# A change to a kernel

A Trainium2 kernel in raw Bass. Each change is traced through the code before it is run; then its result is given, and at the end why.

## The inputs

From the reference program:

~~~python
D_MODEL = 1024
BATCH = 1
SEQ = 1024
DEPTH = 2
N_MIXERS = 2
N_HEADS = 8
HEAD_DIM = 64
V_DIM = 2 * HEAD_DIM
Q_BLOCK = 128
ROPE_THETA = 10000.0
CONV_WIDTH = 3
D_FF = 2816
RMS_EPS = 1e-5
N_ATTN_LAYERS = (DEPTH + N_MIXERS - 1) // N_MIXERS
N_CONV_LAYERS = (DEPTH + N_MIXERS - 2) // N_MIXERS
kernel_name = 'hybrid_diffattn_shortconv_encoder'
_drawn_inputs = setup_inputs
def setup_inputs(seed: int = 0) -> dict:
    key = jax.random.key(seed)
    ks = jax.random.split(key, 24)
    def nrm(k, shape, scale):
        return jax.random.normal(k, shape, dtype=jnp.float32) * scale
    NA, NC, L = N_ATTN_LAYERS, N_CONV_LAYERS, DEPTH
    x = nrm(ks[0], (BATCH, SEQ, D_MODEL), 1.0)
    positions = jnp.broadcast_to(jnp.arange(SEQ, dtype=jnp.int32), (BATCH, SEQ))
    return {
        'x': x,
        'positions': positions,
        'attn_norm_g': 1.0 + nrm(ks[1], (NA, D_MODEL), 0.02),
        'attn_w_qkv': nrm(ks[2], (NA, D_MODEL, 3 * D_MODEL), D_MODEL ** -0.5),
        'attn_lambda_q1': nrm(ks[3], (NA, HEAD_DIM), 0.1),
        'attn_lambda_k1': nrm(ks[4], (NA, HEAD_DIM), 0.1),
        'attn_lambda_q2': nrm(ks[5], (NA, HEAD_DIM), 0.1),
        'attn_lambda_k2': nrm(ks[6], (NA, HEAD_DIM), 0.1),
        'attn_subln_g': 1.0 + nrm(ks[7], (NA, V_DIM), 0.02),
        'attn_w_o': nrm(ks[8], (NA, D_MODEL, D_MODEL), D_MODEL ** -0.5),
        'conv_norm_g': 1.0 + nrm(ks[9], (NC, D_MODEL), 0.02),
        'conv_w_in': nrm(ks[10], (NC, D_MODEL, 3 * D_MODEL), D_MODEL ** -0.5),
        'conv_w': nrm(ks[11], (NC, CONV_WIDTH, D_MODEL), CONV_WIDTH ** -0.5),
        'conv_w_out': nrm(ks[12], (NC, D_MODEL, D_MODEL), D_MODEL ** -0.5),
        'ffn_norm_g': 1.0 + nrm(ks[13], (L, D_MODEL), 0.02),
        'ffn_w_up': nrm(ks[14], (L, D_MODEL, 2 * D_FF), D_MODEL ** -0.5),
        'ffn_conv_w': nrm(ks[15], (L, CONV_WIDTH, 2 * D_FF), CONV_WIDTH ** -0.5),
        'ffn_conv_b': nrm(ks[16], (L, 2 * D_FF), 0.02),
        'ffn_w_down': nrm(ks[17], (L, D_FF, D_MODEL), D_FF ** -0.5),
        'final_norm_g': 1.0 + nrm(ks[18], (D_MODEL,), 0.02),
    }
def setup_inputs(seed=0):
    import zlib
    import numpy as np
    out = dict(_drawn_inputs(seed))
    spreads = {}
    factors = {'attn_lambda_q2': 35.789,
     'attn_subln_g': 2.86,
     'conv_norm_g': 2.721,
     'ffn_norm_g': 2.842,
     'ffn_conv_b': 2.929,
     'final_norm_g': 8.422}
    for name, (base, spread) in spreads.items():
        noise = np.random.default_rng([zlib.crc32(name.encode()), seed]).standard_normal(out[name].shape)
        drawn = base * np.exp(spread * noise) if base else spread * noise
        out[name] = __import__('jax').numpy.asarray(drawn.astype(out[name].dtype))
    for name, factor in factors.items():
        out[name] = (out[name] * factor).astype(out[name].dtype)
    return out
~~~

## The kernel

This version passes the check below. Parts that the changes do not touch are left out, as marked.

~~~python
from contextlib import ExitStack
import numpy as np
import concourse.bass as bass
from concourse import mybir
F32 = mybir.dt.float32
F32R = mybir.dt.float32r
I32 = mybir.dt.int32
ALU = mybir.AluOpType
ACT = mybir.ActivationFunctionType
AX_X = mybir.AxisListType.X
P = 128
D = 1024
S = 1024
KT = D // P
HALF = 512
DFF = 2816
FT = DFF // P
HEADS = 8
HD = 64
# ... lines 20 to 24 left out
SCALE = HD ** -0.5
# ... lines 26 to 35 left out
T_QKV = 0
T_WO = T_QKV + 3 * HEADS
# ... lines 38 to 45 left out
KP = KT // 2
DMA_SCRATCH = 1024
def wait(eng, sem, value):
    if isinstance(value, int) and value <= 0:
        return
    eng.wait_ge(sem, value)
def build(nc, x_in, positions, weights, ups, params_in, consts_in, lams_in, out):
    ctx = ExitStack()
    with ctx:
        def sb(name, shape, dt=F32, stack=ctx):
# ... lines 56 to 64 stand in the diff
        con = sb("con", [P, N_CONST])
        ones = sb("ones", [P, P])
        lam = sb("lam", [P, 8])
# ... lines 68 to 71 left out
        K = 1024
        XR = (nc.sbuf_base + 63) // 64 * 64
        AR = XR + 32 * K
        ER = AR + 168 * K
        def at(name, shape, where, dt=F32):
            return nc.alloc_sbuf_tensor_at(name, shape, dt, offset=where)
        X = at("X", [P, KT, S], XR)
        XGh = at("XGh", [P, KT, S], AR, F32R)
        XGl = at("XGl", [P, KT, S], AR + 32 * K, F32R)
        cu = at("cu", [P, S + 2], AR + 64 * K)
# ... lines 82 to 87 stand in the diff
        Wraw = [at(f"Wraw{t}", [P, 1024], ER + 8 * K * t + 4 * K) for t in range(2)]
        XB = [at(f"XB{t}", [P, 2, 7, HALF], AR + 28 * K * t, F32R) for t in range(KP)]
        XBf = [at(f"XBf{t}", [P, 2, 7, HALF], AR + 28 * K * t) for t in range(KP)]
        U1 = [at(f"U1_{t}", [P, 2, 4, HALF], AR + w * K, F32R) for t, w in enumerate((152, 112))]
        U1f = [at(f"U1f_{t}", [P, 2, 4, HALF], AR + w * K) for t, w in enumerate((152, 112))]
        U2 = [at(f"U2_{t}", [P, 2, 3, HALF], AR + w * K, F32R) for t, w in enumerate((140, 128))]
        U2f = [at(f"U2f_{t}", [P, 2, 3, HALF], AR + w * K) for t, w in enumerate((140, 128))]
        rawg = at("rawg", [P, S + 2], XR + 4 * K)
        rawv = at("rawv", [P, S + 2], XR + 4 * K + 4160)
        Tg = at("Tg", [P, S], XR + 4 * K + 8320)
        Tv = at("Tv", [P, S], XR + 8 * K + 8320)
        sP1, sP5, sU2 = (at(f"sP{t}", [P, HALF], XR + 12 * K + 8320 + 2 * K * t) for t in range(3))
        FR = at("FR", [P, S], XR + 28 * K)
        S4f = at("S4f", [P, HALF], ER + 16 * K)
        h_at = [144, 152, 160] + [8 * t for t in range(18)] + [144]
        Hs = [at(f"H{t}", [P, 2, S], AR + w * K, F32R) for t, w in enumerate(h_at)]
# ... lines 104 to 124 stand in the diff
        ot3 = sq[:, 0:1, 6 * P:8 * P]
        dg = cu[:, 0:QT * P]
        lams = cu[:, 0:4 * HD]
        def slot(s):
            return PS[:, s * 1024:(s + 1) * 1024]
        def gcol(norm, kt):
            return par[:, C_NORM + norm * KT + kt:C_NORM + norm * KT + kt + 1]
        w_in = [sem("w_in0"), sem("w_in1")]
        w_hi, w_lo, tile_done = sem("w_hi"), sem("w_lo"), sem("tile_done")
        x_in_sem = [sem(f"x_in{k}") for k in range(KT)]
# ... lines 135 to 141 stand in the diff
        N = [dict(x=sem(f"n{n}_x_final"), hi=sem(f"n{n}_hi"), lo=sem(f"n{n}_lo"), sq=sem(f"n{n}_sq"),
                  used=sem(f"n{n}_sq_used")) for n in range(5)]
        sum_done, sum_read, r_made, first_s3 = sem("norm_sum"), sem("norm_sum_read"), sem("norm_r"), sem("first_s3")
# ... lines 145 to 155 stand in the diff
        inv_done, co_done, a_done, t_done = sem("inverse_done"), sem("coef_done"), sem("a_done"), sem("t_done")
        ah_made, al_made = sem("ah_made"), sem("al_made")
        s0sq_done, dg_done = sem("s0sq_done"), sem("dg_done")
        pv_half = sem("pv_half")
        pv_done, o_copied, o_sq, ss_done = sem("pv_done"), sem("o_copied"), sem("o_squared"), sem("ss_done")
        ln_done, z_done, o_scaled = sem("ln_done"), sem("z_done"), sem("o_scaled")
        yh_made, yl_made = sem("yh_made"), sem("yl_made")
        c_free, cu_made, ct_mid, ct_made = sem("conv_mm_free"), sem("cu_made"), sem("ct_mid"), sem("ct_made")
        cy_made, cyh, cyl, c_pad = sem("cy_made"), sem("cyh_made"), sem("cyl_made"), sem("conv_pad")
        F = {k: sem(f"ffn_{k}") for k in ("a0", "a1", "b0", "b1", "sums", "hi", "lo", "mm", "out", "ev", "rn", "mid",
# ... lines 166 to 170 left out
        def load_tile(eng, n, s, cols=1024):
            wait(eng, tile_done, n - 1)
            eng.dma_start(Wraw[s][:, 0:cols], weights[bass.ds(n, 1), :, 0:cols].rearrange("a p n -> p (a n)")
                          ).then_inc(w_in[s], 16)
        def split_hi(act, n_half, s, cols=1024):
            act.wait_ge(w_in[s], 16 * (n_half + 1))
            act.activation(Wst[s][:, 0, 0:cols], Wraw[s][:, 0:cols], ACT.Copy).then_inc(w_hi, 1)
        def split_lo(pool, n, s, cols=1024):
            pool.wait_ge(w_hi, n + 1)
            pool.tensor_tensor(Wst[s][:, 1, 0:cols], Wraw[s][:, 0:cols], Wst[s][:, 0, 0:cols].bitcast(F32), ALU.subtract
                               ).then_inc(w_lo, 1)
# ... lines 182 to 187 left out
        def products(pe, ps, wh, wl, mh, ml, first, last):
            for w, m, begin in ((wh, mh, first), (wh, ml, False), (wl, mh, False)):
                for h in range(2):
                    ins = pe.matmul(ps[:, h * HALF:(h + 1) * HALF], w, m[:, h * HALF:(h + 1) * HALF],
                                    start=begin, stop=last and w is wl)
            return ins
        def full_job(pe, n, s, ps_slot, mh, ml, ready=None):
            pe.wait_ge(w_lo, n + 1)
            for kt in range(KT):
# ... lines 197 to 200 left out
                ins = products(pe, slot(ps_slot), Wst[s][:, 0, c], Wst[s][:, 1, c], mh[:, kt, :], ml[:, kt, :],
                               kt == 0, kt == KT - 1)
            ins.then_inc(tile_done, 1)
        def square_sum(pe, n):
            src = X[:, 0, :] if n in (1, 3) else acc[:, :]
            pe.wait_ge(N[n]["used"], KT - 1)
            for h in range(2):
                ins = pe.matmul(slot(3)[:, h * HALF:(h + 1) * HALF], ones[:, :], src[:, h * HALF:(h + 1) * HALF],
# ... lines 209 to 218 left out
        def norm_square(act, n, kt):
            x_ready(act, n, kt)
            wait(act, N[n]["used"], kt - 2)
            dst = acc[:, :] if kt == 0 else sq[:, kt % 2, :]
# ... lines 223 to 236 left out
        def norm_factor(act, n):
            act.preload_act_table_set("natural_log_exp_and_others")
            act.wait_ge(sum_done, n + 1)
            dst = FR if n in (1, 3) else R
# ... lines 241 to 273 left out
        def _(sp):
            sp.dma_start(X[:, 0, :], x_in[0]).then_inc(x_in_sem[0], 16)
# ... lines 276 to 279 left out
            for kt in range(1, KT):
                sp.dma_start(X[:, kt, :], x_in[kt]).then_inc(x_in_sem[kt], 16)
            load_tile(sp, 1, 1)
            sp.wait_ge(N[0]["lo"], KT)
            sp.wait_ge(N[0]["sq"], KT)
# ... lines 285 to 346 stand in the diff
            def up_a(l, p):
                f, s = F, p % 2
                sp.dma_start(U1f[s][:, 1, 0:4:3, :], ups[l * FT + p, :, 0:2, :]).then_inc(f[f"a{s}"], 16)
# ... lines 350 to 352 left out
            def dense(l, base, n):
                for kt in range(KT):
                    load_tile(sp, base + kt + 2, kt % 2, down_cols(base + kt + 2))
                    sp.wait_ge(N[n]["x"], kt + 1)
                    sp.dma_start(x_dram[kt], X[:, kt, :]).then_inc(x_st[kt], 16)
# ... lines 358 to 413 left out
            for kt in range(KT):
                sp.wait_ge(final_out, kt + 1)
                sp.dma_start(out[kt], X[:, kt, :]).then_inc(stored, 16)
            sp.wait_ge(stored, 16 * KT)
        @block.tensor
# ... lines 419 to 425 stand in the diff
            def qkv_pair(pair, first):
                for a in range(2):
                    h = pair * 2 + a
                    n = pair * 6 + a * 3
                    wait(pe, v_out, h)
                    full_job(pe, n, a, 0, XGh, XGl, (N[0]["hi"], N[0]["lo"]) if first and a == 0 else None)
                    wait(pe, rot_read, 2 * h - 1)
                    full_job(pe, n + 1, (a + 1) % 2, 1, XGh, XGl)
                    if first and a == 0:
                        square_sum(pe, 0)
                    wait(pe, rot_read, 2 * h)
                    full_job(pe, n + 2, a, 2, XGh, XGl)
# ... lines 438 to 441 left out
            pe.wait_ge(small_in, 48)
            qkv_pair(0, True)
            with pe.Fori(1, HEADS // 2) as pair:
# ... lines 445 to 460 stand in the diff
                wait(pe, al_made, i)
# ... lines 462 to 479 stand in the diff
                pe.wait_ge(dg_done, 2 * u + 2)
                wait(pe, ln_done, u)
                pe.matmul(slot(3)[:, HALF:HALF + 2 * P], ones[:, :], osq, start=True, stop=False)
                for t in range(2):
                    b = 2 * quarter + t
                    ins = pe.matmul(slot(3)[:, HALF + t * P:HALF + (t + 1) * P], ones[:, :],
                                    dg[:, b * P:(b + 1) * P], start=False, stop=t == 1)
                ins.then_inc(ss_done, 1)
            def dense_ahead(a, kts):
                pe.wait_ge(w_lo, T_WO + a + 1)
                pe.wait_ge(e_done, 2 * HEADS * QT)
                for kt in kts:
# ... lines 492 to 494 left out
                    ins = products(pe, slot(a), Wst[a][:, 0, c], Wst[a][:, 1, c], Yh[:, kt, :], Yl[:, kt, :],
                                   kt == 0, kt == KT - 1)
                if kt == KT - 1:
                    ins.then_inc(tile_done, 1)
            def step(h, ii, first=False, tail=False, parity=0):
                i = h * QT + ii
                if not tail:
# ... lines 502 to 516 stand in the diff
            pe.wait_ge(rot_read, 2 * HEADS - 1)
            run_steps(pe, step, 12)
            def dense(d, base):
                def one_of(n):
                    wait(pe, N[1 + 2 * d]["x"], n - 1)
                    full_job(pe, n + base, n % 2, n % 2, Yh, Yl, (cyh, cyl) if n == 0 else None)
# ... lines 523 to 536 left out
            def up_product(p, o, kps):
                role = (0, 2, 0, 1, 0, 2, 0)[o]
                ps = bank(p, role)
                for kp in kps:
                    wh, wl = up_weight(p, o, kp)
                    bh, bl = XB[kp][:, 0, o, :], XB[kp][:, 1, o, :]
                    begin = kp == 0 and o in (O_A11, O_S1, O_A12)
                    pe.matmul(ps, wh, bh, start=begin, stop=False, skip_group_check=True)
                    pe.matmul(ps, wh, bl, start=False, stop=False, skip_group_check=True)
                    ins = pe.matmul(ps, wl, bh, start=False, stop=kp == KP - 1, skip_group_check=True)
                return ins
            def ffn(l, base, n):
# ... lines 549 to 590 left out
                def down(j, tiles, first, last):
# ... lines 592 to 594 left out
                    for t in tiles:
# ... lines 596 to 598 left out
                        ins = products(pe, down_slot(j), Wst[s][:, 0, k], Wst[s][:, 1, k],
# ... lines 600 to 636 left out
        def _(act):
# ... lines 638 to 647 left out
                norm_square(act, 0, kt)
            def qkv_pair(pair, first):
                for a in range(2):
# ... lines 651 to 656 stand in the diff
                        if first and c == 1:
                            act.wait_ge(tab, 10)
                            act.activation(sin_r, sin_r, ACT.Sin).then_inc(sin_done, 1)
# ... lines 660 to 699 stand in the diff
                    q = (ii - 2) % QT
                    act.wait_ge(t_done, i - 1)
                    if q % 2 == 0:
                        wait(act, pv_done, h * 4 + (ii - 2) // 2 - 1)
                    act.activation(Ah[q // 2 % 2][:, :, q % 2 * P:(q % 2 + 1) * P],
                                   slot(2).rearrange("p (t n) -> p t n", n=P), ACT.Copy).then_inc(ah_made, 1)
                if not tail:
                    act.wait_ge(nb_done, 2 * i + 1)
                    wait(act, a_done, i - 1)
                    act.activation(P0[ii % 2], slot(0), ACT.Exp, bias=nb[:, 2 * (ii % 2):2 * (ii % 2) + 1],
                                   scale=-1.0, accum_out=rsum[:, 0, ii:ii + 1]).then_inc(e_done, 1)
                    act.wait_ge(nb_done, 2 * i + 2)
                    wait(act, t_done, i - 3)
                    act.activation(P1[ii % 4], slot(1), ACT.Exp, bias=nb[:, 2 * (ii % 2) + 1:2 * (ii % 2) + 2],
                                   scale=-1.0, accum_out=rsum[:, 1, ii:ii + 1]).then_inc(e_done, 1)
                if on(ii - 6, first, tail):
                    u = h * 4 + (ii - 6) // 2
                    act.wait_ge(ss_done, u + 1)
                    act.activation(z, slot(3)[:, HALF:HALF + 2 * P], ACT.Ln, scale=1.0 / VD).then_inc(ln_done, 1)
                    act.wait_ge(ln_done, u + 1)
                    act.activation(z, z, ACT.Exp, scale=-0.5).then_inc(z_done, 1)
                if on(ii - 5, first, tail):
                    u = h * 4 + (ii - 5) // 2
                    act.wait_ge(pv_done, u + 1)
                    wait(act, o_scaled, u)
                    act.activation(osb, slot(3)[:, 0:2 * P], ACT.Copy, scale=lam[:, 5:6]).then_inc(o_copied, 1)
                    wait(act, ss_done, u)
                    act.activation(osq, slot(3)[:, 0:2 * P], ACT.Square).then_inc(o_sq, 1)
                if on(ii - 8, first, tail):
                    u, uq = h * 4 + (ii - 8) // 2, (ii - 8) // 2
# ... lines 730 to 745 stand in the diff
                g, i = G[l], kt // 2
                act.wait_ge(N[n]["x"], kt + 1)
                if kt >= 6:
                    act.wait_ge(tile_done, (T_WO, T_COUT)[l] + KT)
                dst = XBf[i][:, 1, 0:5:4, :] if kt % 2 == 0 else XBf[i][:, 1, 3:6:2, :]
                act.activation(dst, X[:, kt, :].rearrange("p (a n) -> p a n", a=2), ACT.Copy, scale=gcol(n, kt)
# ... lines 752 to 754 left out
                if kt % 2 == 0:
                    act.wait_ge(g["t"], 5 * i + 2)
                    act.activation(XB[i][:, 0, 0:2, :], XBf[i][:, 1, 0:2, :], ACT.Copy).then_inc(N[n]["hi"], 1)
                else:
                    act.wait_ge(g["t"], 5 * i + 5)
                    act.activation(XB[i][:, 0, 2:7, :], XBf[i][:, 1, 2:7, :], ACT.Copy).then_inc(N[n]["hi"], 1)
            def square_in_place(n, kt):
                act.wait_ge(x_st[kt], 16 if n == 1 else 32)
                act.activation(X[:, kt, :], X[:, kt, :], ACT.Square).then_inc(N[n]["sq"], 1)
# ... lines 764 to 793 left out
            def ffn(l, base, n):
# ... lines 795 to 799 left out
                def middle(p, kind):
                    act.wait_ge(f["rn"], nth(l, "rn", 2 * p + kind + 1))
                    wait(act, f["h"], nth(l, "h", p))
                    src = rawg if kind == 0 else rawv
                    act.activation(conv_ps(kind), src[:, 1:S + 1], ACT.Identity, bias=ffn_col(l, p, kind, 3),
                                   scale=ffn_col(l, p, kind, 1)).then_inc(f["mid"], 1)
# ... lines 806 to 867 left out
        def _(dve):
# ... lines 869 to 903 left out
            dve.wait_ge(r_made, 0 + 1)
            value_out(0)
            dve.wait_ge(sin_done, 2)
            dve.wait_ge(lam_exp, 1)
            dve.scalar_tensor_tensor(out=lam[:, 4:5], in0=lam[:, 3:4], scalar=-LAMBDA_INIT, in1=lam[:, 2:3],
                                     op0=ALU.add, op1=ALU.subtract).then_inc(lam_done, 1)
# ... lines 910 to 916 stand in the diff
                for q in range(4):
                    o, i = slice(32 * q, 32 * q + 32), slice(32 * (q ^ 1), 32 * (q ^ 1) + 32)
                    ins = dve.tensor_tensor(rot_b[o], slot(ps_slot)[i], sin_r[o], ALU.mult)
# ... lines 920 to 945 stand in the diff
                b = 2 * (ii % 2) + c
                dve.wait_ge(s_done, 2 * i + c + 1)
                dve.tensor_reduce(nb[:, b:b + 1], slot(c), axis=AX_X, op=ALU.min).then_inc(nb_done, 1)
            def step(h, ii, first=False, tail=False, parity=0):
                i = h * QT + ii
                if not tail:
                    minimum(i, ii, 0)
                if lagged(ii - 1, first, tail):
                    dve.wait_ge(e_done, 2 * i)
                    wait(dve, co_done, 2 * i - 2)
# ... lines 956 to 963 left out
                if lagged(ii - 2, first, tail):
                    q = (ii - 2) % QT
                    cols = slice(q % 2 * P, (q % 2 + 1) * P)
# ... lines 967 to 976 stand in the diff
                dve.tensor_tensor(X[:, kt, :], ps, X[:, kt, :], ALU.add).then_inc(N[norm]["x"], 1)
                if norm < 4 and kt:
# ... lines 979 to 981 left out
            def operands(l, n, kt):
# ... lines 983 to 985 left out
                def lo(a, b, count):
                    dve.wait_ge(N[n]["hi"], count)
                    dve.tensor_tensor(XB[i][:, 1, a:b, :], XBf[i][:, 1, a:b, :], XB[i][:, 0, a:b, :].bitcast(F32),
                                      ALU.subtract).then_inc(N[n]["lo"], 1)
                dve.wait_ge(g["cp"], kt + 1)
                if kt % 2 == 0:
                    for j in (O_T2, O_T1):
                        dve.tensor_tensor(o(j), o(O_T3), o(O_B11), ALU.subtract).then_inc(g["t"], 1)
# ... lines 994 to 1012 left out
            def ffn(l, base, n):
                f = F
                dve.wait_ge(N[n]["used"], KT - 1)
                for t in (rawg, rawv):
                    dve.memset(t[:, 0:1], 0.0)
                    ins = dve.memset(t[:, S + 1:S + 2], 0.0)
# ... lines 1019 to 1101 left out
            def conv_tile(ft):
# ... lines 1103 to 1117 left out
                dve.tensor_tensor(c_t, slot(2), R[:, :], ALU.mult).then_inc(c_free, 1)
# ... lines 1119 to 1121 left out
                dve.tensor_tensor(Yl[:, bass.ds(ft, 1), :], sq[:, 0:1, :], Yh[:, bass.ds(ft, 1), :].bitcast(F32),
                                  ALU.subtract).then_inc(cyl, 1)
# ... lines 1124 to 1129 left out
            dve.wait_ge(r_made, 4 + 1)
            for kt in range(KT):
                dve.scalar_tensor_tensor(out=X[:, kt, :], in0=X[:, kt, :], scalar=gcol(4, kt), in1=R[:, :],
                                         op0=ALU.mult, op1=ALU.mult).then_inc(final_out, 1)
        @block.gpsimd
# ... lines 1135 to 1155 stand in the diff
                if lagged(ii - 1, first, tail):
                    q = (ii - 1) % QT
                    pool.wait_ge(inv_done, i)
                    pool.tensor_tensor(coef[:, 1:2], coef[:, 0:1], lam[:, 4:5], ALU.mult).then_inc(co_done, 1)
                    pool.wait_ge(co_done, 2 * i - 1)
                    wait(pool, a_done, i - 1)
                    pool.tensor_tensor(coef[:, 3:4], coef[:, 1:2], rsum[:, 0, q:q + 1], ALU.mult).then_inc(co_done, 1)
                    wait(pool, dg_done, i - 1)
# ... lines 1164 to 1166 left out
                    wait(pool, ss_done, h * 4 + (ii - 9) // 2 + 2)
                    pool.tensor_tensor(dg[:, q * P:(q + 1) * P], con[:, C_EPSI:C_EPSI + P],
                                       coef[:, 2:3].to_broadcast([P, P]), ALU.mult).then_inc(dg_done, 1)
                if on(ii - 9, first, tail):
                    u, uq = h * 4 + (ii - 9) // 2, (ii - 9) // 2
                    dst = bass.ds(h + uq // 4, 1), slice(uq % 4 * 2 * P, (uq % 4 + 1) * 2 * P)
                    pool.wait_ge(yh_made, u + 1)
                    pool.tensor_tensor(Yl[:, dst[0], dst[1]], ot3, Yh[:, dst[0], dst[1]].bitcast(F32), ALU.subtract
                                       ).then_inc(yl_made, 1)
                if on(ii - 7, first, tail):
                    u = h * 4 + (ii - 7) // 2
# ... lines 1178 to 1189 stand in the diff
                if part == 0:
                    pool.wait_ge(f[f"b{s}"], nth(l, "b", 16 * (p // 2 + 1)))
                    pool.tensor_tensor(U1f[s][:, 1, O_S1, :], U2f[s][:, 1, 1, :], U2f[s][:, 1, 2, :], ALU.add
# ... lines 1193 to 1195 left out
                    pool.tensor_tensor(U1f[s][:, 1, O_S2, :], U1f[s][:, 1, O_S1, :], U1f[s][:, 1, O_A11, :], ALU.subtract
# ... lines 1197 to 1266 left out
def _down_tiles(w):
    out = np.zeros((len(CHUNKS), KT, P, D), np.float32)
    for c, (f0, f1) in enumerate(CHUNKS):
        part = w[f0 * P:f1 * P].reshape(f1 - f0, P, KT, P).transpose(2, 1, 0, 3)
# ... lines 1271 to 1275 left out
def kernel(x, positions, attn_norm_g, attn_w_qkv, attn_lambda_q1, attn_lambda_k1, attn_lambda_q2, attn_lambda_k2,
# ... lines 1277 to 1301 left out
    ins = {
# ... lines 1303 to 1309 left out
        args.append(nc.dram_tensor(name, v.shape, mybir.dt.from_np(v.dtype), kind="ExternalInput").ap())
# ... lines 1311 to 1314 left out
~~~

## The check

Each version is built for the chip and then run in the instruction-level simulator with its race detector on. The run must end, and the outputs must be finite and agree with the reference within bounds. A version can fail by a data race, a semaphore race, a deadlock, NaN or inf, wrong values, a read of memory that it has not written, or a refusal by the build. The simulator fills memory that was never written with NaN and refuses most reads of bytes that still belong to an earlier tile.

## Change 1, to the kernel above

~~~diff
--- before.py
+++ after.py
@@ -56,9 +56,9 @@
             return stack.enter_context(nc.sbuf_tensor(name, shape, dt))
         def sem(name):
             return ctx.enter_context(nc.semaphore(name))
-        q_dram = nc.dram_tensor("q_scratch", (HEADS, P, S), F32, kind="Internal").ap()
-        k_dram = nc.dram_tensor("k_scratch", (HEADS, P, S), F32, kind="Internal").ap()
-        v_dram = nc.dram_tensor("v_scratch", (HEADS, P, S), F32, kind="Internal").ap()
+        q_dram = [nc.dram_tensor(f"q{w}_scratch", (HEADS, P, S), F32, kind="Internal").ap() for w in ("h", "l")]
+        k_dram = [nc.dram_tensor(f"k{w}_scratch", (HEADS, P, S), F32, kind="Internal").ap() for w in ("h", "l")]
+        v_dram = [nc.dram_tensor(f"v{w}_scratch", (HEADS, P, S), F32, kind="Internal").ap() for w in ("h", "l")]
         x_dram = nc.dram_tensor("x_scratch", (KT, P, S), F32, kind="Internal").ap()
         h_dram = nc.dram_tensor("h_scratch", (FT, P, S), F32, kind="Internal").ap()
         par = sb("par", [P, N_PARAM])
@@ -82,6 +82,11 @@
         R = at("R", [P, S], AR + 80 * K)
         Yh = at("Yh", [P, KT, S], AR + 84 * K, F32R)
         Yl = at("Yl", [P, KT, S], AR + 116 * K, F32R)
+        Xr = at("Xr", [P, 4, S], XR + 16 * K, F32R)
+        Xf = at("Xf", [P, 4, S], XR + 16 * K)
+        Gf = at("Gf", [P, KT, S], AR)
+        Yhf = at("Yhf", [P, KT, S], AR + 84 * K)
+        Ylf = at("Ylf", [P, KT, S], AR + 116 * K)
         sq = at("sq", [P, 2, S], AR + 152 * K)
         acc = at("acc", [P, S], AR + 160 * K)
         Wst = [at(f"Wst{t}", [P, 2, 1024], ER + 8 * K * t, F32R) for t in range(2)]
@@ -104,21 +109,24 @@
         Hf = [at(f"Hf{t}", [P, S], AR + w * K + 4 * K) for t, w in enumerate(h_at)]
         PS = ctx.enter_context(nc.psum_tensor("PS", [P, 4096], F32))
         ident = con[:, C_IDENT:C_IDENT + P]
-        cos_r, sin_r, rot_a, rot_b, q_res, k_res, v_res, vt_res = (X[:, t, :] for t in range(KT))
+        cos_r, sin_r, rot_a, rot_b, q_res, k_res, v_res = (X[:, t, :] for t in range(KT - 1))
+        q_hl, k_hl, v_hl = ([Yh[:, t, :], Yl[:, t, :]] for t in range(3))
         P0 = [X[:, 0, :], X[:, 1, :]]
         P1 = [X[:, 2, :], X[:, 3, :], R[:, :], sq[:, 1, :]]
-        land = [X[:, 4 + r, :] for r in range(4)] + [acc[:, :]]
-        Kh = [[Yh[:, 6 + c, :] for c in range(2)], [XGh[:, c, :] for c in range(2)]]
-        Kl = [[Yl[:, 6 + c, :] for c in range(2)], [XGh[:, 2 + c, :] for c in range(2)]]
-        Q_later, Q_first = [XGh[:, 4, :], XGh[:, 5, :]], [Yh[:, 5, :], Yl[:, 5, :]]
-        V = [XGh[:, 6, :], XGh[:, 7, :]]
-        land_first = [sq[:, 0, :], sq[:, 1, :]]
+        def head_tiles(g, x, yh, yl):
+            k = [[[yh[:, 6 + c, :] for c in range(2)], [yl[:, 6 + c, :] for c in range(2)]],
+                 [[g[:, c, :] for c in range(2)], [g[:, 2 + c, :] for c in range(2)]]]
+            q = [[x[:, 0, :], x[:, 1, :]], [g[:, 4, :], g[:, 5, :]], [yh[:, 5, :], yl[:, 5, :]]]
+            v = [[x[:, 2, :], x[:, 3, :]], [g[:, 6, :], g[:, 7, :]]]
+            return k, q, v
+        KK, QQ, VV = head_tiles(XGh, Xr, Yh, Yl)
+        KKf, QQf, VVf = head_tiles(Gf, Xf, Yhf, Ylf)
         def is_first(h):
             return isinstance(h, int) and h == 0
         def is_last(h):
             return isinstance(h, int) and h == HEADS - 1
-        def Q_of(h):
-            return Q_first if is_first(h) else Q_later
+        def q_set(h, parity):
+            return 2 if is_first(h) else parity
         Ah = [XGl[:, 2 * b:2 * b + 2, :].rearrange("p a (t n) -> p (a t) n", n=2 * P) for b in range(2)]
         Al = [XGl[:, 4 + 2 * b:6 + 2 * b, :].rearrange("p a (t n) -> p (a t) n", n=2 * P) for b in range(2)]
         osq, osb, z, ot = (sq[:, 0, t * 2 * P:(t + 1) * 2 * P] for t in range(4))
@@ -135,7 +143,6 @@
         x_again = [sem(f"x_again{k}") for k in range(2)]
         x_st = [sem(f"x_stored{k}") for k in range(KT)]
         h_in = [sem(f"h_in{k}") for k in range(8)]
-        first_in = [sem("k_first"), sem("q_first"), sem("v_first")]
         small_in, ones_set, pos_in = sem("small_in"), sem("ones_set"), sem("pos_in")
         lam_ch = sem("lam_ch")
         stored = sem("stored")
@@ -145,11 +152,11 @@
         G = [dict(cp=sem(f"g{l}_copied"), t=sem(f"g{l}_t_made")) for l in range(2)]
         final_out = sem("final_out")
         v_out, rot_read, rot_sum = sem("v_out"), sem("rot_read"), sem("rot_sum")
-        vt_done, vt_out, q_out, k_out = sem("vt_done"), sem("vt_out"), sem("q_out"), sem("k_out")
+        vt_done, q_out, k_out = sem("vt_done"), sem("q_out"), sem("k_out")
         q_st, k_st, v_st = sem("q_stored"), sem("k_stored"), sem("v_stored")
         tab, sin_done = sem("rotary_tables"), sem("sin_done")
         lam_sum, lam_exp, lam_done = sem("lam_sum"), sem("lam_exp"), sem("lam_done")
-        land_in = [sem(f"landed{r}") for r in range(5)]
+        k_in, q_in, v_in = sem("k_landed"), sem("q_landed"), sem("v_landed")
         kh_made, kl_made, qh_made, ql_made = sem("kh_made"), sem("kl_made"), sem("qh_made"), sem("ql_made")
         vh_made, vl_made = sem("vh_made"), sem("vl_made")
         s_done, nb_done, e_done = sem("s_done"), sem("nb_done"), sem("e_done")
@@ -285,62 +292,67 @@
             sp.dma_start(rot_a.bitcast(I32), positions.partition_broadcast(P)).then_inc(pos_in, 16)
             def whole(dram, h):
                 return dram[bass.ds(h, 1)].rearrange("a p n -> p (a n)")
-            def load_part(dst, dram, h, c, landed):
-                for half in range(2):
-                    sp.dma_start(dst[half * HD:(half + 1) * HD, :],
-                                 dram[bass.ds(h, 1), c * HD:(c + 1) * HD, :].rearrange("a p n -> p (a n)")
-                                 ).then_inc(landed, 16)
+            def load_rows(dst, half, dram, h, c, landed):
+                sp.dma_start(dst[half * HD:(half + 1) * HD, :],
+                             dram[bass.ds(h, 1), c * HD:(c + 1) * HD, :].rearrange("a p n -> p (a n)")
+                             ).then_inc(landed, 16)
+            def load_k(h, parity):
+                for c in range(2):
+                    for w in range(2):
+                        for half in range(2):
+                            load_rows(KKf[parity][w][c], half, k_dram[w], h, c, k_in)
+            def load_q(h, qs):
+                for c in range(2):
+                    for w in range(2):
+                        load_rows(QQf[qs][c], w, q_dram[w], h, c, q_in)
+            def load_v(h, parity):
+                for w in range(2):
+                    sp.dma_start(VVf[parity][w], whole(v_dram[w], h)).then_inc(v_in, 16)
             def qkv_head(h, a):
                 n = h * 3
                 load_tile(sp, n + 2, a % 2)
                 load_tile(sp, n + 3, (a + 1) % 2)
-                sp.wait_ge(q_out, h + 1)
-                sp.dma_start(whole(q_dram, h), q_res).then_inc(q_st, 16)
+                sp.wait_ge(ql_made, h + 1)
+                for w in range(2):
+                    sp.dma_start(whole(q_dram[w], h), q_hl[w].bitcast(F32)).then_inc(q_st, 16)
                 load_tile(sp, n + 4, a % 2)
-                sp.wait_ge(vt_out, h + 1)
-                sp.dma_start(whole(v_dram, h), vt_res).then_inc(v_st, 16)
-                sp.wait_ge(k_out, h + 1)
-                sp.dma_start(whole(k_dram, h), k_res).then_inc(k_st, 16)
+                sp.wait_ge(vl_made, h + 1)
+                for w in range(2):
+                    sp.dma_start(whole(v_dram[w], h), v_hl[w].bitcast(F32)).then_inc(v_st, 16)
+                sp.wait_ge(kl_made, h + 1)
+                for w in range(2):
+                    sp.dma_start(whole(k_dram[w], h), k_hl[w].bitcast(F32)).then_inc(k_st, 16)
             for a in range(2):
                 qkv_head(a, a)
-            sp.wait_ge(r_made, 0 + 1)
-            sp.wait_ge(k_st, 16)
-            for c in range(2):
-                load_part(land_first[c], k_dram, 0, c, first_in[0])
-            sp.wait_ge(v_st, 16)
-            sp.dma_start(land[4], whole(v_dram, 0)).then_inc(first_in[2], 16)
-            for a in range(2):
-                qkv_head(2 + a, a)
-            sp.wait_ge(kl_made, 2)
-            sp.wait_ge(q_st, 16)
-            for c in range(2):
-                load_part(land_first[c], q_dram, 0, c, first_in[1])
-            with sp.Fori(2, HEADS // 2) as pair:
+            sp.wait_ge(k_st, 32)
+            load_k(0, 0)
+            sp.wait_ge(q_st, 32)
+            load_q(0, 2)
+            with sp.Fori(1, HEADS // 2) as pair:
                 for a in range(2):
                     qkv_head(pair * 2 + a, a)
-            sp.wait_ge(k_st, 16 * HEADS)
-            sp.wait_ge(q_st, 16 * HEADS)
-            sp.wait_ge(v_st, 16 * HEADS)
-            def load_k(h):
-                for c in range(2):
-                    sp.wait_ge(kl_made, 2 * h + c - 1)
-                    load_part(land[c], k_dram, h, c, land_in[c])
-            def load_q(h):
-                for c in range(2):
-                    sp.wait_ge(ql_made, 4 * h + c - 1)
-                    load_part(land[2 + c], q_dram, h, c, land_in[2 + c])
-            def load_v(h):
-                sp.wait_ge(vl_made, 2 * h)
-                sp.dma_start(land[4], whole(v_dram, h)).then_inc(land_in[4], 16)
-            load_k(1)
-            load_q(1)
-            load_v(1)
-            with sp.Fori(2, HEADS) as h:
-                load_k(h)
-                load_q(h)
-                load_v(h)
-            sp.wait_ge(kl_made, 2 * HEADS)
-            sp.wait_ge(ql_made, 4 * HEADS)
+            sp.wait_ge(k_st, 32 * HEADS)
+            sp.wait_ge(q_st, 32 * HEADS)
+            sp.wait_ge(v_st, 32 * HEADS)
+            def load_head(h, parity, first=False):
+                if not first:
+                    sp.wait_ge(s_done, 16 * (h - 1))
+                sp.wait_ge(k_in, 128 * h)
+                load_k(h, parity)
+                sp.wait_ge(q_in, 64 * h)
+                load_q(h, parity)
+                if not first:
+                    sp.wait_ge(pv_done, 4 * (h - 1))
+                sp.wait_ge(v_in, 32 * h)
+                load_v(h, parity)
+            sp.wait_ge(vt_done, HEADS)
+            load_v(0, 0)
+            sp.wait_ge(tile_done, T_WO)
+            load_head(1, 1, True)
+            for h in range(2, HEADS):
+                load_head(h, h % 2)
+            sp.wait_ge(s_done, 16 * (HEADS - 1))
+            sp.wait_ge(pv_done, 4 * (HEADS - 1))
             sp.dma_start(X[:, 4:8, :], x_in[4:8].rearrange("k p n -> p k n")).then_inc(x_again[1], 16)
             sp.wait_ge(t_done, HEADS * QT)
             sp.dma_start(X[:, 0:4, :], x_in[0:4].rearrange("k p n -> p k n")).then_inc(x_again[0], 16)
@@ -419,7 +431,7 @@
         def _(pe):
             def v_transpose(h):
                 pe.wait_ge(v_out, h + 1)
-                wait(pe, vt_out, h)
+                wait(pe, vl_made, h)
                 for t in range(KT):
                     ins = pe.transpose(slot(3)[:, t * P:(t + 1) * P], v_res[:, t * P:(t + 1) * P], ident)
                 ins.then_inc(vt_done, 1)
@@ -445,16 +457,15 @@
                 qkv_pair(pair, False)
             def scores(h, i, q, parity):
                 for c in range(2):
-                    if q == 0:
-                        pe.wait_ge(kl_made, 2 * h + c + 1)
-                    if q % 4 == 0:
-                        pe.wait_ge(ql_made, 4 * h + q // 2 + c + 1)
+                    if q == 0 and c == 0:
+                        pe.wait_ge(k_in, 128 * (h + 1))
+                        pe.wait_ge(q_in, 64 * (h + 1))
                     wait(pe, e_done, 2 * i + c - 1)
                     for half in range(2):
                         cols = slice(half * HALF, (half + 1) * HALF)
-                        qs = Q_of(h)[c][:, q * P:(q + 1) * P]
-                        pe.matmul(slot(c)[:, cols], qs, Kh[parity][c][:, cols], start=True, stop=False)
-                        ins = pe.matmul(slot(c)[:, cols], qs, Kl[parity][c][:, cols], start=False, stop=True)
+                        qs = QQ[q_set(h, parity)][c][:, q * P:(q + 1) * P]
+                        pe.matmul(slot(c)[:, cols], qs, KK[parity][0][c][:, cols], start=True, stop=False)
+                        ins = pe.matmul(slot(c)[:, cols], qs, KK[parity][1][c][:, cols], start=False, stop=True)
                     ins.then_inc(s_done, 1)
             def transposes(i, q):
                 pe.wait_ge(a_done, i + 1)
@@ -462,18 +473,18 @@
                 for t in range(KT):
                     ins = pe.transpose(slot(2)[:, t * P:(t + 1) * P], P1[q % 4][:, t * P:(t + 1) * P], ident)
                 ins.then_inc(t_done, 1)
-            def values(h, u, quarter, part):
+            def values(h, u, quarter, part, parity):
                 b = quarter % 2
                 if part == 0:
                     pe.wait_ge(al_made, 2 * u + 2)
                     wait(pe, o_sq, u)
-                if quarter == 0:
-                    pe.wait_ge(vl_made, 2 * h + part + 1)
+                if quarter == 0 and part == 0:
+                    pe.wait_ge(v_in, 32 * (h + 1))
                 for t in range(4 * part, 4 * part + 4):
                     c = slice(t * P, (t + 1) * P)
                     for w, m in ((0, Ah[b]), (0, Al[b]), (1, Ah[b])):
                         first, last = t == 0 and w == 0 and m is Ah[b], t == KT - 1 and w == 1
-                        ins = pe.matmul(slot(3)[:, 0:2 * P], V[w][:, c], m[:, t, :], start=first, stop=last)
+                        ins = pe.matmul(slot(3)[:, 0:2 * P], VV[parity][w][:, c], m[:, t, :], start=first, stop=last)
                 ins.then_inc((pv_half, pv_done)[part], 1)
             def subln_sum(u, quarter):
                 pe.wait_ge(o_sq, u + 1)
@@ -502,15 +513,15 @@
                     scores(h, i, ii, parity)
                 if first and ii == 2:
                     pe.wait_ge(rot_read, 2 * HEADS)
-                    pe.wait_ge(vt_out, HEADS)
+                    pe.wait_ge(vl_made, HEADS)
                 if lagged(ii - 2, first, tail):
                     transposes(i - 2, (ii - 2) % QT)
                 if on(ii - 6, first, tail):
                     subln_sum(h * 4 + (ii - 6) // 2, (ii - 6) // 2 % 4)
                 if on(ii - 4, first, tail):
-                    values(h, h * 4 + (ii - 4) // 2, (ii - 4) // 2 % 4, 0)
+                    values(h, h * 4 + (ii - 4) // 2, (ii - 4) // 2 % 4, 0, parity if ii >= 4 else 1 - parity)
                 if on(ii - 5, first, tail):
-                    values(h, h * 4 + (ii - 5) // 2, (ii - 5) // 2 % 4, 1)
+                    values(h, h * 4 + (ii - 5) // 2, (ii - 5) // 2 % 4, 1, parity if ii >= 5 else 1 - parity)
                 if tail:
                     dense_ahead(*((0, (0, 1)), (0, (2, 3)), (0, (4, 5, 6)), (1, (0, 1, 2)), (1, (3, 4, 5, 6)))[ii - QT])
             pe.wait_ge(v_out, HEADS)
@@ -651,6 +662,13 @@
                     h = pair * 2 + a
                     for j in range(3):
                         c = 3 * a + j
+                        if j == 2:
+                            act.wait_ge(q_out, h + 1)
+                            wait(act, q_st, h * 32)
+                            act.activation(q_hl[0], q_res, ACT.Copy, scale=-SCALE).then_inc(qh_made, 1)
+                            act.wait_ge(vt_done, h + 1)
+                            wait(act, v_st, h * 32)
+                            act.activation(v_hl[0], slot(3), ACT.Copy).then_inc(vh_made, 1)
                         split_hi(act, pair * 3 + (c + 2) // 2, c % 2)
                         if first and c == 0:
                             norm_factor(act, 0)
@@ -660,40 +678,12 @@
                             act.activation(cos_r, cos_r, ACT.Sin).then_inc(sin_done, 1)
                             act.wait_ge(lam_sum, 4)
                             act.activation(lam[:, 2:4], lam[:, 0:2], ACT.Exp).then_inc(lam_exp, 1)
-                        if j == 2:
-                            act.wait_ge(vt_done, h + 1)
-                            wait(act, v_st, h * 16)
-                            act.activation(vt_res, slot(3), ACT.Copy).then_inc(vt_out, 1)
+                    act.wait_ge(k_out, h + 1)
+                    wait(act, k_st, h * 32)
+                    act.activation(k_hl[0], k_res, ACT.Copy).then_inc(kh_made, 1)
             for pair in range(HEADS // 2):
                 qkv_pair(pair, pair == 0)
-                if pair == 1:
-                    for c in range(2):
-                        act.wait_ge(first_in[0], 64)
-                        act.activation(Kh[0][c], land_first[c], ACT.Copy).then_inc(kh_made, 1)
-                if pair == 2:
-                    act.wait_ge(first_in[1], 64)
-                    for part in range(2):
-                        for c in range(2):
-                            cols = slice(part * HALF, (part + 1) * HALF)
-                            act.activation(Q_first[c][:, cols], land_first[c][:, cols], ACT.Copy, scale=-SCALE
-                                           ).then_inc(qh_made, 1)
             act.preload_act_table_set("natural_log_exp_and_others")
-            def k_hi(h, parity, c):
-                if not (isinstance(h, int) and h == 1):
-                    act.wait_ge(s_done, 16 * (h - 1))
-                act.wait_ge(land_in[c], 32 * h)
-                act.activation(Kh[parity][c], land[c], ACT.Copy).then_inc(kh_made, 1)
-            def q_hi(h, c, part):
-                cols = slice(part * HALF, (part + 1) * HALF)
-                if not (isinstance(h, int) and h == 1):
-                    act.wait_ge(s_done, 16 * h + c + 8 * part - 9)
-                act.wait_ge(land_in[2 + c], 32 * h)
-                act.activation(Q_later[c][:, cols], land[2 + c][:, cols], ACT.Copy, scale=-SCALE).then_inc(qh_made, 1)
-            def v_hi(h, part):
-                cols = slice(part * HALF, (part + 1) * HALF)
-                wait(act, (pv_half, pv_done)[part], 4 * h)
-                act.wait_ge(*((first_in[2], 16) if is_first(h) else (land_in[4], 16 * h)))
-                act.activation(V[0][:, cols], land[4][:, cols], ACT.Copy).then_inc(vh_made, 1)
             def step(h, ii, first=False, tail=False, parity=0):
                 i = h * QT + ii
                 if lagged(ii - 2, first, tail):
@@ -730,16 +720,6 @@
                     act.wait_ge(o_scaled, u + 1)
                     act.activation(Yh[:, bass.ds(h + uq // 4, 1), uq % 4 * 2 * P:(uq % 4 + 1) * 2 * P], ot3, ACT.Copy
                                    ).then_inc(yh_made, 1)
-                if tail:
-                    return
-                if ii in (3, 4):
-                    v_hi(h, ii - 3)
-                if ii in (0, 1) and not first:
-                    q_hi(h, ii, 1)
-                if ii in (1, 2) and not is_last(h):
-                    k_hi(h + 1, 1 - parity, ii - 1)
-                if ii in (4, 5) and not is_last(h):
-                    q_hi(h + 1, ii - 4, 0)
             act.wait_ge(lam_done, 2)
             run_steps(act, step, 14)
             def spread(l, n, kt, between=None):
@@ -910,7 +890,7 @@
             tabled(11, dve.tensor_tensor(cos_r, cos_r, R[:, :], ALU.mult))
             tabled(12, dve.scalar_tensor_tensor(out=sin_r, in0=sin_r, scalar=con[:, C_SIGN:C_SIGN + 1], in1=R[:, :],
                                                 op0=ALU.mult, op1=ALU.mult))
-            def rotate(n_done, n_rot, ps_slot, res, out_sem, h, st_sem, before, count):
+            def rotate(n_done, n_rot, ps_slot, res, out_sem, before, count):
                 dve.wait_ge(tile_done, n_done)
                 wait(dve, before, count)
                 dve.tensor_tensor(rot_a, slot(ps_slot), cos_r, ALU.mult).then_inc(rot_sum, 1)
@@ -920,26 +900,21 @@
                 ins.then_inc(rot_read, 1)
                 dve.wait_ge(rot_sum, n_rot)
                 dve.wait_ge(rot_read, n_rot)
-                wait(dve, st_sem, h * 16)
                 dve.tensor_tensor(res, rot_a, rot_b, ALU.add).then_inc(out_sem, 1)
             def qkv_head(h):
                 if not is_first(h):
                     value_out(h)
-                rotate(3 * h + 2, 2 * h + 1, 1, q_res, q_out, h, q_st, k_out, h)
-                rotate(3 * h + 3, 2 * h + 2, 2, k_res, k_out, h, k_st, q_out, h + 1)
-            def q_lo(h, c, part, src):
-                up, cols = slice(HD, P), slice(part * HALF, (part + 1) * HALF)
-                dve.wait_ge(qh_made, 4 * h + 2 * part + c + 1)
-                dst = Q_of(h)[c][up, cols]
-                dve.scalar_tensor_tensor(out=dst, in0=src[c][up, cols], scalar=-SCALE, in1=dst.bitcast(F32),
+                rotate(3 * h + 2, 2 * h + 1, 1, q_res, q_out, kl_made, h)
+                dve.wait_ge(qh_made, h + 1)
+                dve.scalar_tensor_tensor(out=q_hl[1], in0=q_res, scalar=-SCALE, in1=q_hl[0].bitcast(F32),
                                          op0=ALU.mult, op1=ALU.subtract).then_inc(ql_made, 1)
+                rotate(3 * h + 3, 2 * h + 2, 2, k_res, k_out, ql_made, h + 1)
+                dve.wait_ge(vh_made, h + 1)
+                dve.tensor_tensor(v_hl[1], slot(3), v_hl[0].bitcast(F32), ALU.subtract).then_inc(vl_made, 1)
+                dve.wait_ge(kh_made, h + 1)
+                dve.tensor_tensor(k_hl[1], k_res, k_hl[0].bitcast(F32), ALU.subtract).then_inc(kl_made, 1)
             qkv_head(0)
-            with dve.Fori(1, 6) as h:
-                qkv_head(h)
-            for part in range(2):
-                for c in range(2):
-                    q_lo(0, c, part, land_first)
-            with dve.Fori(6, HEADS) as h:
+            with dve.Fori(1, HEADS) as h:
                 qkv_head(h)
             dve.wait_ge(lam_done, 2)
             def minimum(i, ii, c):
@@ -967,10 +942,6 @@
                     dve.wait_ge(ah_made, i - 1)
                     dve.tensor_tensor(Al[q // 2 % 2][:, :, cols], slot(2).rearrange("p (t n) -> p t n", n=P),
                                       Ah[q // 2 % 2][:, :, cols].bitcast(F32), ALU.subtract).then_inc(al_made, 1)
-                if ii in (1, 2) and not first:
-                    q_lo(h, ii - 1, 1, land[2:4])
-                if ii in (5, 6) and not is_last(h):
-                    q_lo(h + 1, ii - 5, 0, land[2:4])
             run_steps(dve, step, 9)
             def add_and_norm(kt, ps, jobs, norm):
                 dve.wait_ge(tile_done, jobs)
@@ -1135,21 +1106,9 @@
         def _(pool):
             split_lo(pool, 0, 0)
             split_lo(pool, 1, 1)
-            def k_lo(h, parity, c, src):
-                pool.wait_ge(kh_made, 2 * h + c + 1)
-                pool.tensor_tensor(Kl[parity][c], src[c], Kh[parity][c].bitcast(F32), ALU.subtract).then_inc(kl_made, 1)
-            def v_lo(h, part):
-                cols = slice(part * HALF, (part + 1) * HALF)
-                pool.wait_ge(vh_made, 2 * h + part + 1)
-                pool.tensor_tensor(V[1][:, cols], land[4][:, cols], V[0][:, cols].bitcast(F32), ALU.subtract
-                                   ).then_inc(vl_made, 1)
-            for begin, end in ((1, 7), (7, T_WO // 2 + 1)):
-                with pool.Fori(begin, end) as pair:
-                    for a in range(2):
-                        split_lo(pool, pair * 2 + a, a)
-                for c in range(2):
-                    if begin == 1:
-                        k_lo(0, 0, c, land_first)
+            with pool.Fori(1, T_WO // 2 + 1) as pair:
+                for a in range(2):
+                    split_lo(pool, pair * 2 + a, a)
             pool.wait_ge(lam_done, 2)
             def step(h, ii, first=False, tail=False, parity=0):
                 i = h * QT + ii
@@ -1178,12 +1137,6 @@
                     pool.wait_ge(z_done, u + 1)
                     wait(pool, yl_made, u)
                     pool.tensor_tensor(ot, osb, z, ALU.mult).then_inc(o_scaled, 1)
-                if tail:
-                    return
-                if ii in (3, 4):
-                    v_lo(h, ii - 3)
-                if ii in (5, 6) and not is_last(h):
-                    k_lo(h + 1, 1 - parity, ii - 5, land)
             run_steps(pool, step, 15)
             def up_sums(l, p, part):
                 f, s = F, p % 2
~~~

### Trace

1. Hunks, in diff order.
- DRAM scratch: `q_dram`, `k_dram`, `v_dram` become hi/lo pairs.
- New views: `Xr`/`Xf` over X[4..7], `Gf` over XGh, `Yhf`/`Ylf` over Yh/Yl.
- Names: `q_hl, k_hl, v_hl` are Yh/Yl[0..2]. `KK, QQ, VV` replace `Kh, Kl, Q_*, V`, and the landing buffers go.
- Semaphores: `first_in`, `vt_out`, `land_in` go; `k_in, q_in, v_in` come.
- SP: stores hi/lo pairs and loads the operands directly.
- PE: `v_transpose`, `scores`, `values` and the `step` waits change.
- ACT: q/v/k hi copies move into `qkv_pair`, and the hi copies leave `step`.
- DVE: lo parts move into `qkv_head`, and `rotate` loses its store wait.
- Pool: one loop of `split_lo`; `k_lo` and `v_lo` go.

2. DRAM and views. Each store reads `q_hl[w].bitcast(F32)` into an F32 scratch, and each load writes `KKf`, `QQf` or `VVf`, all F32. No cast arises, so the queue on SP is legal; the Trainium skill's DMA page ties casts to GpSimd. PE reads the same bytes as F32R under `XGh`, `Xr`, `Yh`, `Yl`. `Xr` has no writer under that name; its bytes come from `Xf` at the same offset, XR + 16K. The values were rounded when ACT and DVE wrote F32R tiles. Whether the builder demands an F32R producer under the same name is not something the printed code or the Trainium skill says.

3. Layout of the operands. `load_rows(QQf[qs][c], w, q_dram[w], h, c, ...)` puts hi in rows 0..63 and lo in rows 64..127. The old code did this with the `up` slice. K loads both row halves from `k_dram[w]` into `KKf[parity][w][c]`; `scores` multiplies by `KK[parity][0][c]` and `[1][c]`. The product is (hi+lo)·(Kh+Kl), as before. The factor -SCALE is applied once in `q_hl[0]` and once in the lo expression. This closes.

4. Could the QKV phase deadlock, now that ACT waits for `vt_done` before a `split_hi`? In head h at j=2 the split is tile 3h+4 (c=2, pair 0: n_half 2, s 0, tile 4). `vt_done` h+1 needs `v_transpose(h)`. Its call lies in left-out lines after `full_job(pe, n + 2, ...)`. That job uses tile 3h+2, split at j=0. A call deferred past job 3(h+1)+2 would have hung the old SP, which waited for `vt_out` before loading that tile. Both ways of writing the call inside the loop, for h or h-1, leave only h directly after job 3h+2. So the wait is satisfiable.

5. Rest of head 0. SP loads tiles 2 and 3, then waits `ql_made` 1. ACT reaches j=2 after splitting tiles 2 and 3, both loaded. DVE rotates after job 1, raises `q_out`; ACT raises `qh_made`; DVE raises `ql_made`. SP loads tile 4 after `tile_done` 3. DVE rotates K after job 2, waits `vh_made` 1, raises `vl_made`; ACT splits tile 4, waits `k_out` 1, raises `kh_made`; DVE raises `kl_made`. SP stores and goes on. The first head's `sin_done` comes at j=1, before ACT's `q_out` wait. No cycle; heads 3 and 7 repeat this.

6. Is reuse between heads ordered? ACT overwrites `q_hl[0]` after `q_st` h*32, two stores per head of 16. DVE overwrites `q_hl[1]` after `qh_made` h+1, which follows that wait. V and K are the same. `q_res` is rewritten after `kl_made` h; its ACT reader was waited on by `qh_made` and its DVE reader by `ql_made` in the K rotation. `k_res` has its ACT reader behind `kh_made` and its DVE reader behind `kl_made` h. `rot_a` and `rot_b` are covered, since `ql_made` and `kl_made` each follow `q_out` or `k_out` through ACT.

7. PSUM slot 3: ACT reads after `vt_done`, DVE after `vh_made`, PE rewrites after `vl_made` h. Reader never meets reader, and the attention phase waits `vl_made` HEADS at ii 2 before any use of slot 3 at ii 4. `tensor_tensor` has one PSUM input.

8. Can different increments meet the SP wait `k_st` 32? Head 1's K store follows `kl_made` 2, behind ACT's wait for `k_st` 32. So the 32 are head 0's hi and lo. The same holds for `q_st`. Loads use Yh/Yl[6..7] and [5], disjoint from Yh/Yl[0..2].

9. Counts on loading. K makes 8 DMAs, 128 per head; Q makes 4, 64; V makes 2, 32. PE waits 128*(h+1), 64*(h+1), 32*(h+1). SP waits the full previous count before issuing the next head's loads, so no partial counts mix, which is the hazard the Trainium skill's DMA page warns of for a shared semaphore.

10. Are buffers free when loaded? `load_v(0,0)` into X[6], X[7]: `vt_done` 8 ends the reads of `v_res`, and X[7] no longer has a user. Head 1 goes to XGh after `tile_done` 24, the last QKV job. Head 2 takes Yh/Yl[6..7] and X[4..5] after `s_done` 16, and V after `pv_done` 4. Head 6 waits 80 and 20: heads 0..4 done. Head 7 waits 96 and 24: heads 0..5. The x reload over X[4..7] waits 112 and 28, so head 6, the last parity-0 user, is done.

11. Output against operands. Head 0's output enters Yh[0] only after its values, which need `v_in` 32, issued after all stores of `q_hl` finished. Head 6's output enters Yh[6] in head 7's steps; ACT has by then passed the exps of i=55, behind head 6's scores. Yl follows `yh_made`. Both close.

12. Does attention stall? V(h+1) needs `pv_done` 4h, reached at head h, ii 3, before K of h+1 is wanted; K(h+1) needs `s_done` 16h, reached as head h-1's scores end. PE never waits on something behind itself.

13. Parity in `values`. At ii 0..3 the unit belongs to head h-1, so `1 - parity`; part 1 runs at odd ii, switching at 5. For head 1 (parity 1) ii 0 reads parity 0, correct. In the tail, h=7 and ii 8..11 read `parity`, which must be 1. The tail call in `run_steps` is left out, and the signature defaults to `parity=0`; a call without it would read X[6..7] instead of XGh[6..7]. The old code never used parity in the tail. The deciding line is not printed, so no fault is established.

14. Pool: `Fori(1, 13)` splits tiles 2..25, the same as the two old loops. DVE `Fori(1, 8)` covers heads 1..7. Removed ACT waits on `s_done` and `pv_done` guarded only the copies that left.

15. Weighing. Every printed reuse is ordered and every count matches. The riskiest new access is the DMA straight into live operand tiles; `sp.wait_ge(s_done, 16 * (h - 1))` and `sp.wait_ge(pv_done, 4 * (h - 1))` close it. The remaining doubts are the unprinted tail parity, which would give wrong values or a race with the x reload, and the builder's view of F32R operands filled through F32 names. The forecast is a pass.

Verdict before the run: it passes the check (chance of passing: 69 in 100).

### Result

The version read memory that it had not written, or went out of bounds.

~~~text
RuntimeError: Attempt to read data for sbuf tensor Yh_54 (id: 19) accessed memory that's potentially conflicting with
  - Yhf_59 (line 77, 
~~~

## Trying a fix

The message, cut after `line 77, `, refuses a read under the name `Yh_54` of bytes that conflict with `Yhf_59`. `load_k(0, 0)` and `load_q(0, 2)` fill parts of `Yh` through `KKf` and `QQf`, hence through `Yhf`. At the first step `scores` reads `QQ[2]` and `KK[0]`, hence `Yh`. The counts 128 and 64 cover the loads, so the unequal names are the likely fault; `XB` and `XBf` show that not every such alias is refused. The line that set it off is `KKf, QQf, VVf = head_tiles(Gf, Xf, Yhf, Ylf)`. `Xf`, `Gf` and `Ylf` repeat the slip. The loads must write the tensors that PE reads, still as F32 so that no DMA casts. The destination is therefore bitcast at the load. The tail's value parity is fixed at head 7's.

~~~diff
--- before.py
+++ after.py
@@ -84,8 +84,4 @@
         Yl = at("Yl", [P, KT, S], AR + 116 * K, F32R)
         Xr = at("Xr", [P, 4, S], XR + 16 * K, F32R)
-        Xf = at("Xf", [P, 4, S], XR + 16 * K)
-        Gf = at("Gf", [P, KT, S], AR)
-        Yhf = at("Yhf", [P, KT, S], AR + 84 * K)
-        Ylf = at("Ylf", [P, KT, S], AR + 116 * K)
         sq = at("sq", [P, 2, S], AR + 152 * K)
         acc = at("acc", [P, S], AR + 160 * K)
@@ -121,5 +117,4 @@
             return k, q, v
         KK, QQ, VV = head_tiles(XGh, Xr, Yh, Yl)
-        KKf, QQf, VVf = head_tiles(Gf, Xf, Yhf, Ylf)
         def is_first(h):
             return isinstance(h, int) and h == 0
@@ -294,5 +289,5 @@
                 return dram[bass.ds(h, 1)].rearrange("a p n -> p (a n)")
             def load_rows(dst, half, dram, h, c, landed):
-                sp.dma_start(dst[half * HD:(half + 1) * HD, :],
+                sp.dma_start(dst[half * HD:(half + 1) * HD, :].bitcast(F32),
                              dram[bass.ds(h, 1), c * HD:(c + 1) * HD, :].rearrange("a p n -> p (a n)")
                              ).then_inc(landed, 16)
@@ -301,12 +296,12 @@
                     for w in range(2):
                         for half in range(2):
-                            load_rows(KKf[parity][w][c], half, k_dram[w], h, c, k_in)
+                            load_rows(KK[parity][w][c], half, k_dram[w], h, c, k_in)
             def load_q(h, qs):
                 for c in range(2):
                     for w in range(2):
-                        load_rows(QQf[qs][c], w, q_dram[w], h, c, q_in)
+                        load_rows(QQ[qs][c], w, q_dram[w], h, c, q_in)
             def load_v(h, parity):
                 for w in range(2):
-                    sp.dma_start(VVf[parity][w], whole(v_dram[w], h)).then_inc(v_in, 16)
+                    sp.dma_start(VV[parity][w].bitcast(F32), whole(v_dram[w], h)).then_inc(v_in, 16)
             def qkv_head(h, a):
                 n = h * 3
@@ -520,7 +515,9 @@
                     subln_sum(h * 4 + (ii - 6) // 2, (ii - 6) // 2 % 4)
                 if on(ii - 4, first, tail):
-                    values(h, h * 4 + (ii - 4) // 2, (ii - 4) // 2 % 4, 0, parity if ii >= 4 else 1 - parity)
+                    values(h, h * 4 + (ii - 4) // 2, (ii - 4) // 2 % 4, 0,
+                           1 if tail else parity if ii >= 4 else 1 - parity)
                 if on(ii - 5, first, tail):
-                    values(h, h * 4 + (ii - 5) // 2, (ii - 5) // 2 % 4, 1, parity if ii >= 5 else 1 - parity)
+                    values(h, h * 4 + (ii - 5) // 2, (ii - 5) // 2 % 4, 1,
+                           1 if tail else parity if ii >= 5 else 1 - parity)
                 if tail:
                     dense_ahead(*((0, (0, 1)), (0, (2, 3)), (0, (4, 5, 6)), (1, (0, 1, 2)), (1, (3, 4, 5, 6)))[ii - QT])
~~~

Each operand is now written and read under one tensor name, and both sides of every load are F32, so no cast reaches the SP queue. Addresses, counts and space stay as they were. The new risk is the build: it may ask that F32R matmul operands have F32R writers, and the bitcast load is an F32 writer of `Yh`, `Yl`, `XGh` and `Xr`. A second hidden fault in the attention phase is also possible. A pass is somewhat likelier than not. Chance of passing: 57 in 100.

The patched version passed the check.

The run confirms that loading under the reader's own tensor name ends the refusal, and that the build accepts the bitcast destination; the patched version was not run on a chip. The patch only quiets the check: addresses, transfers and waits of the loads are as before, and nothing of the change is given up. The remark in the try that `XB` and `XBf` show that not every such alias is refused does not hold. There ACT fills `XB[i][:, 0, ...]`, and DVE reads `XBf[i][:, 1, a:b, :]` and writes `XB[i][:, 1, a:b, :]`, so `up_product` reads under the name that wrote last. The tail parity hunk guesses at the left-out `run_steps`. No run tested it alone, so it is not proven.

## Why change 1 failed

The deciding rule is the check's own: it refuses most reads of bytes that still belong to an earlier tile. Each `alloc_sbuf_tensor_at` makes its own tensor, even at an address already in use, and the semaphore waits order the accesses in time without changing that ownership. The bytes belong to the tensor that wrote them last, here `Yhf`. Overlapping allocations alone are not refused: `XB` and `XBf` share an address, but DVE rewrites the low parts under `XB` before `up_product` reads them under `XB`.

Before the change these lines were protected by the copies. The landings were rewritten by ACT, DVE and Pool into `Kh`, `Q_first` and the rest, under the names that PE reads.

From the code, a chip would not be harmed by this naming (not run).

The trace in hindsight. Step 2 came nearest. It wrote "its bytes come from `Xf` at the same offset" and then left the matter as whether the builder wants an F32R producer. The builder raised no objection; the simulator's ownership of bytes was at stake, and the check's description states that rule. Following head 0 from `load_rows(QQf[qs][c], ...)` to `qs = QQ[q_set(h, parity)][c]` shows no write under `Yh` in between. That marks the place at risk before any run.

Step 15 ranked this doubt as one of two remaining and forecast a pass, though step 2 had already found no writer under the read name for `Xr`. It also took the waits on `s_done` and `pv_done` to close the DMA into the operand tiles; they order the reuse but leave the bytes with the tensor that the DMA wrote. Its other doubt, the tail parity in step 13, stays open: the patched version sets that parity to 1, so its pass does not show what the lines of the change would have done. The counts in steps 8 to 10 and 14 hold on recounting.

To carry over. When any engine or DMA writes bytes through a second tensor allocated over the first, as here once the on-chip copies were gone, check that each read uses the tensor name that last wrote those bytes; a `.bitcast` of the read tensor keeps one owner.
